# A change to a kernel

A Trainium2 kernel in raw Bass. Each change is traced through the code before it is run; then its result is given, and at the end why.

## The inputs

From the reference program:

~~~python
D_MODEL = 1024
BATCH = 1
SEQ = 512
DEPTH = 1
CHUNK = 64
SG_BLOCK = 128
A_WIDTH = 1024
A_GROUPS = 8
A_GROUP_DIM = A_WIDTH // A_GROUPS
B_WIDTH = 1024
B_GROUPS = 8
CONV_WIDTH = 3
D_FF = 4 * D_MODEL
N_BRANCHES = 2
EPS = 1e-6
IN_COLS = 2 * A_WIDTH + 3 * B_WIDTH + N_BRANCHES * D_MODEL
Q_BLOCK = 128
SB_HEAD_DIM = 64
SB_HEADS = (D_MODEL // 2) // SB_HEAD_DIM
SB_WIDTH = SB_HEADS * SB_HEAD_DIM
GLA_HEADS = 4
GLA_DV = (D_MODEL // 2) // GLA_HEADS
GLA_DK = GLA_DV // 2
GLA_VWIDTH = GLA_HEADS * GLA_DV
GLA_KWIDTH = GLA_HEADS * GLA_DK
GLA_GATE_RANK = 16
GLA_TAU = 16.0
MIX_WIDTH = SB_WIDTH + GLA_VWIDTH
D_FF_2 = 2816
N_MOD = 6
IN_SPLITS = (SB_WIDTH, SB_WIDTH, SB_WIDTH,
             GLA_KWIDTH, GLA_KWIDTH, GLA_VWIDTH,
             GLA_VWIDTH, GLA_GATE_RANK)
IN_WIDTH = sum(IN_SPLITS)
_drawn_inputs = setup_inputs
def setup_inputs(seed=0):
    out = dict(first_inputs(seed))
    for name, value in second_inputs(seed + 1).items():
        if name != "x":
            out[name + "_2"] = value
    return out
def setup_inputs(seed=0):
    import zlib
    import numpy as np
    out = dict(_drawn_inputs(seed))
    spreads = {}
    factors = {'b_gate': 8.0,
     'g_norm1_2': 2.686,
     'g_gla_out_2': 6.492,
     'g_norm2_2': 3.897,
     'b_conv_2': 8.0,
     'g_final_2': 2.878}
    for name, (base, spread) in spreads.items():
        noise = np.random.default_rng([zlib.crc32(name.encode()), seed]).standard_normal(out[name].shape)
        drawn = base * np.exp(spread * noise) if base else spread * noise
        out[name] = __import__('jax').numpy.asarray(drawn.astype(out[name].dtype))
    for name, factor in factors.items():
        out[name] = (out[name] * factor).astype(out[name].dtype)
    return out
~~~

## The kernel

This version passes the check below. Parts that the changes do not touch are left out, as marked.

~~~python
from contextlib import ExitStack
import concourse.bass as bass
from concourse import mybir
P = 128
S = 512
D = 1024
KT = D // P
UNIT = 256
NBLK = S // P
EPS = 1e-6
F2 = 2816
SB_HEADS, SB_DIM = 8, 64
GLA_HEADS, DK, DV, CHUNK = 4, 64, 128, 64
NCH = S // CHUNK
RANK = 16
# ... lines 16 to 30 left out
MADE = {}
# ... lines 32 to 41 left out
ADA = 3 * P
HEADS_AT_ONCE = 2
PARTS = 4
ITEMS = [[(2, 0), (3, 2 * P)], [(1, 0)], [(0, 0)]]
# ... lines 46 to 53 left out
def mixer_schedule():
    attend = {(8, 0): 0, (9, 0): 1, (10, 1): 2, (11, 2): 3, (13, 0): 4, (14, 2): 5, (17, 0): 6, (17, 3): 7, (18, 3): 8,
              (19, 3): 9, (20, 3): 10, (21, 3): 11, (22, 3): 12, (23, 3): 13}
    others = {(9, 2): [("k_dec", 0)], (9, 3): [("turn_k", 0)], (10, 2): [("k_dec", 1)], (10, 3): [("turn_k", 1)],
              (11, 1): [("turn_gv", 0)], (12, 1): [("turn_gv", 1)], (13, 1): [("turn_gv", 2)], (14, 1): [("turn_gv", 3)],
              (15, 0): [("kv", 0)], (15, 2): [("kv", 1)], (16, 0): [("kv", 2)], (16, 2): [("kv", 3)],
              (19, 1): [("o", 0)], (20, 0): [("o", 1)], (20, 1): [("ms", 0)], (20, 2): [("ms", 1)],
              (21, 0): [("o", 2)], (21, 1): [("o", 3)], (21, 2): [("ms", 2)], (22, 0): [("ms", 3)],
              (22, 1): [("gated", 0), ("gated", 1)]}
    order = [("tile", 0)]
# ... lines 64 to 75 stand in the diff
                if step < N_ITEMS:
                    order.append(("z", step))
                    shaped.append(step)
                if 1 <= step <= N_ITEMS:
                    order.append(("tri", step - 1))
                if step >= 2:
                    order.append(("pv", step - 2))
    order += [("gated", 2), ("gated", 3)]
    return order
MIXER = mixer_schedule()
AUX2 = {e: n for n, e in enumerate(e for e in MIXER if e[0] in ("turn_v", "fg", "turn_k", "turn_gv", "kv", "o", "ms"))}
def item(m):
    pair, kind = m // len(ITEMS), m % len(ITEMS)
    blocks = [(i, P * i, S - P * i, c0) for i, c0 in ITEMS[kind]]
    return pair, kind, blocks, sum(width for _, _, width, _ in blocks)
def build(nc, a, out):
    ctx = ExitStack()
    with ctx:
        def sb(name, cols, dt=F32, parts=P):
            return ctx.enter_context(nc.sbuf_tensor(name, [parts, cols], dt))
        def sem(name):
            return ctx.enter_context(nc.semaphore(name))
# ... lines 98 to 106 stand in the diff
        raw = [sb(f"raw{j}", KT * UNIT) for j in range(2)]
        w_hi = [sb(f"weights_hi{k}", KT * P, F32R) for k in range(4)]
        w_lo = [sb(f"weights_lo{k}", KT * P, F32R) for k in range(4)]
        x = sb("x_features", KT * S)
        gates = sb("gates", KT * S)
        kept = sb("kept", KT * S)
        mixw = sb("mix_weights", 8 * P)
        mixb = sb("mix_bias", 8 * P)
        table = sb("vector_table", 512)
# ... lines 116 to 128 stand in the diff
        raw_gf = sb("raw_gf", KT * RANK)
        ident = sb("identity", P)
        ones = sb("ones", P)
# ... lines 132 to 139 stand in the diff
            return ctx.enter_context(nc.psum_tensor(name, [P, n * S], F32))[:, :]
        ps = [banks(f"bank{k}", 1) for k in range(2)]
        two_banks, two_aux = banks("bank23", 2), banks("aux01", 2)
# ... lines 143 to 148 stand in the diff
        gate_e = [under_hi0[:, (6 + p) * S:(7 + p) * S] for p in range(2)]
        states = under_hi0[:, 4 * S:8 * S]
        k_tok = under_lo0[:, 4 * S:6 * S]
        gf_t = yb[0:RANK, S:2 * S]
# ... lines 153 to 158 stand in the diff
        vec_rows = shared[:, 0:4 * P]
        ws_rows = kept[:, 1024:2048]
        ssum3 = yb[:, 2 * S:3 * S]
        one = ones[:, 0:1]
        sq3 = [yb[:, S:2 * S], yb[:, 3 * S:4 * S]]
        scaled = [tA[0][:, :], tA[1][:, :], gk[0], gk[1]]
        mean_w, eps_sq = (columns2[:, n:n + 1] for n in range(2))
# ... lines 166 to 173 stand in the diff
            sem(n) for n in ("vec_loaded", "late_loaded", "ws_loaded", "small_loaded"))
        x_loaded = [sem(f"x_loaded{c}") for c in range(4)]
        consts, masks_begun = sem("consts"), sem("masks_begun")
        rows_turned, table_kept, ws_turned, ws_kept, x_turned, x_kept = (
            sem(n) for n in ("rows_turned", "table_kept", "ws_turned", "ws_kept", "x_turned", "x_kept"))
        c_ready, gain2_done = sem("c_ready"), sem("gain2_done")
        raw_landed = [sem(f"raw_landed{j}") for j in range(2)]
        w_hi_done, w_lo_done, tile_done = sem("w_hi_done"), sem("w_lo_done"), sem("tile_done")
        bank_read = [sem(f"bank_read{k}") for k in range(4)]
        value, act_hi, operand = sem("value"), sem("act_hi"), sem("operand")
        sq_done, sum_added, sq3_done, sum3_added, norm_summed, rms_done, inv_done, norm_spread = (
            sem(n) for n in ("sq_done", "sum_added", "sq3_done", "sum3_added", "norm_summed", "rms_done", "inv_done",
                             "norm_spread"))
        v_turned, v_kept, v_sumsq, v_rms, v_inv, v_normed = (
            sem(n) for n in ("v_turned", "v_kept", "v_sumsq", "v_rms", "v_inv", "v_normed"))
        mixed, mix_biased, tap0, tap1, tap2 = (sem(n) for n in ("mixed", "mix_biased", "tap0", "tap1", "tap2"))
        ada_landed, ada_step, ada_turned, mod_done = (sem(n) for n in ("ada_landed", "ada_step", "ada_turned", "mod_done"))
        silu_done = sem("silu_done")
        n2_rms_kept = sem("n2_rms_kept")
        aux2_filled, aux2_read = sem("aux2_filled"), sem("aux2_read")
        gf_hi, gf_lo = sem("gf_hi"), sem("gf_lo")
        g_abs, g_exp, g_log, g_sp, g_cum, g_rest, g_dec, k_dec, g_state, o_sq, g_inv, g_scaled = (
# ... lines 196 to 203 stand in the diff
        block = ctx.enter_context(nc.Block())
        F = FIRST
        MIX_Q = F["w2"]
        LAST_K = (F2 - 2 * D) // P
        mixer_columns = [2 * S, 2 * S + UNIT, 0, S, 3 * S + UNIT, 4 * S, 4 * S + UNIT, UNIT, S + UNIT, 3 * S,
                         5 * S, 5 * S + UNIT]
        def heads(buf, c0, width):
            return buf.rearrange("p (e n) -> p e n", e=HEADS_AT_ONCE)[:, :, c0:c0 + width]
        def diagonals(buf, kind):
            if kind == 0:
                return buf.rearrange("p (e b n) -> p e b n", e=HEADS_AT_ONCE, n=2 * P)[:, :, :, 0:P]
            return heads(buf, 0, P)
        def mix_slot(kind):
            t = MIX_TILE[kind]
            return bank_read[t % 4], MIX_Q + t // 4 + 1
# ... lines 219 to 226 left out
        def _(sp):
            xt = a["x"][0].rearrange("(b p) n -> p b n", p=P)
            for c in range(4):
                cs = slice(c * 2 * P, (c + 1) * 2 * P)
                sp.dma_start(gates[:, :].rearrange("p (b n) -> p b n", b=NBLK)[:, :, cs], xt[:, :, cs])\
                  .then_inc(x_loaded[c], 16)
            def unit(q, j, w, row_tile, column, k_tiles=KT):
                if not (isinstance(q, int) and q == 0):
                    sp.wait_ge(w_lo_done, 4 * (q - 1) + 2 * j + 2)
                sp.dma_start(raw[j][:, 0:k_tiles * UNIT].rearrange("p (k n) -> p k n", n=UNIT),
                             rows(w)[:, bass.ds(row_tile, k_tiles), bass.ds(column, UNIT)])\
                  .then_inc(raw_landed[j], 16)
            def columns(q0, w, c0, n=2):
                with sp.Fori(0, n) as i:
# ... lines 241 to 256 left out
            with sp.Fori(0, 4) as c:
                for part in range(2):
                    with sp.Fori(0, 2) as i:
# ... lines 260 to 269 left out
            with sp.Fori(0, 2) as c:
                with sp.Fori(0, 4) as i:
                    for j in range(2):
                        unit(F["mlp"] + 6 * c + i, j, w_up, 0, D * c + UNIT * i + F2 * j)
                with sp.Fori(0, 2) as i:
# ... lines 275 to 281 left out
                    unit(F["last_down"] + i, j, w_down, 2 * KT, 2 * UNIT * i + UNIT * j, LAST_K)
            ov = out[0].rearrange("(b p) n -> p b n", p=P)
            gv = gates[:, :].rearrange("p (b n) -> p b n", b=NBLK)
            for half in range(2):
                sp.wait_ge(out_kept, 4 * (half + 1))
                sp.dma_start(ov[:, :, half * S:(half + 1) * S], gv[:, :, half * S:(half + 1) * S])\
                  .then_inc(out_written, 16)
            sp.wait_ge(out_written, 32)
        @block.gpsimd
        def _(pool):
            pool.memset(ident[:, :], 0.0).then_inc(masks_begun, 1)
            pool.memset(neg_tri[:, :], -1.0).then_inc(masks_begun, 1)
            pool.memset(before[:, :], 1.0).then_inc(masks_begun, 1)
# ... lines 295 to 301 stand in the diff
            pool.memset(ones[:, :], 1.0).then_inc(consts, 1)
            pool.memset(mean_w, 1.0 / D).then_inc(consts, 1)
            pool.memset(eps_sq, EPS * EPS).then_inc(consts, 1)
            pool.memset(mean_h[:, :], 1.0 / DV).then_inc(consts, 1)
            pool.memset(neg_one[:, :], -1.0).then_inc(consts, 1)
            pool.memset(epsc[:, :], EPS).then_inc(consts, 1)
            pool.dma_start(ws_rows.rearrange("p (g j) -> p g j", g=8),
                           a["w_s"][0].rearrange("g i j -> i g j")).then_inc(ws_loaded, 16)
            pool.dma_start(mixb[:, :], a["b_s"][0].rearrange("g i -> (g i)").partition_broadcast(P)).then_inc(small_loaded, 16)
            pool.dma_start(wfg, a["w_fg2_2"][0]).then_inc(small_loaded, 16)
            pool.dma_start(raw_gf[:, :].rearrange("p (k n) -> p k n", n=RANK),
                           rows(a["w_in_2"][0])[:, :, 6 * S:6 * S + RANK]).then_inc(small_loaded, 16)
            with pool.Fori(0, 16) as piece:
                pool.wait_ge(ada_step, 1 + KT * piece)
                pool.dma_start(ada_raw.rearrange("p (k n) -> p k n", n=ADA),
                               rows(a["w_ada_2"][0])[:, :, bass.ds(ADA * piece, ADA)]).then_inc(ada_landed, 16)
            for m in range(N_ITEMS):
                pool.wait_ge(w_exp, m + 1)
                e = diagonals(E[m % 3], m % len(ITEMS))
                pool.affine_select(out=e, in_=e, compare_op=ALU.is_gt, fill=0.0, base=0,
                                   pattern=[[0, n] for n in e.shape[1:-1]] + [[1, P]],
                                   channel_multiplier=-1).then_inc(w_masked, 1)
        @block.tensor
        def _(pe):
            def stream(q, tiles, op, ready=None, k_tiles=KT, first=0, last=None, free=None, bank=None):
                last = k_tiles if last is None else last
                if first == 0:
                    for k in tiles:
# ... lines 330 to 332 left out
                        elif not (isinstance(q, int) and q == 0):
                            pe.wait_ge(bank_read[k], q)
                a_hi, a_lo = OP[op]
                for kt in range(first, last):
# ... lines 337 to 339 left out
                    for k in tiles:
# ... lines 341 to 344 left out
                        mm = pe.matmul(dst[:, :], wl, ah, start=False, stop=(kt == k_tiles - 1))
                        if kt == k_tiles - 1:
                            mm.then_inc(tile_done, 1)
# ... lines 348 to 351 left out
            def made(base):
                return lambda kt: pe.wait_ge(operand, base + kt + 1)
# ... lines 354 to 356 left out
            def ada_turn(piece):
                pe.wait_ge(ada_step, 1 + KT * piece)
                for m in range(3):
                    mm = pe.matmul(aux[3][:, bass.ds(3 * piece + m, 1)], acc[:, m * P:(m + 1) * P], one,
                                   start=True, stop=True)
                mm.then_inc(ada_turned, 1)
# ... lines 363 to 368 left out
            def turn(dst, src, signal):
                for b in range(NBLK):
                    mm = pe.transpose(dst[:, b * P:(b + 1) * P], src[:, b * P:(b + 1) * P], ident[:, :])
                mm.then_inc(signal, 1)
            def sum_squares(norm):
                if norm == "between":
                    pe.wait_ge(sum_added, summed(norm, 9))
                    for b in range(NBLK):
                        mm = pe.matmul(aux[0][:, b:b + 1], ssum[:, b * P:(b + 1) * P], mean_w, start=True, stop=True)
                    mm.then_inc(norm_summed, 1)
# ... lines 379 to 385 left out
                for b in range(NBLK):
                    pe.matmul(aux[0][:, b:b + 1], sums[:, b * P:(b + 1) * P], mean_w, start=(b == 0), stop=False,
                              skip_group_check=True)
# ... lines 389 to 392 left out
                for b in range(NBLK):
                    mm = pe.matmul(aux[0][:, b:b + 1], last[:, b * P:(b + 1) * P], mean_w, start=False,
                                   stop=(b == NBLK - 1), skip_group_check=True)
                mm.then_inc(norm_summed, 1)
            def spread_rms(norm, bank=1):
                pe.wait_ge(inv_done, NORM[norm] + 1)
                for b in range(NBLK):
                    mm = pe.matmul(aux[bank][:, b * P:(b + 1) * P],
                                   rms[:, NBLK + b:NBLK + b + 1].to_broadcast([P, P]), ident[:, :], start=True, stop=True)
                mm.then_inc(norm_spread, 1)
            pe.wait_ge(consts, 9)
            for d in range(KT):
# ... lines 405 to 408 left out
                for b in range(NBLK):
                    mm = pe.transpose(X_BANKS[d % 4][:, b * P:(b + 1) * P],
# ... lines 411 to 415 left out
            for g in range(8):
# ... lines 417 to 419 left out
                mm = pe.transpose(bank[:, g % 4 * P:(g % 4 + 1) * P], ws_rows[:, g * P:(g + 1) * P], ident[:, :])
# ... lines 421 to 428 left out
            def mix(g):
# ... lines 430 to 434 left out
                for b in range(NBLK):
                    mm = pe.matmul(aux[g % 2][:, b * P:(b + 1) * P], kept[:, b * D + g * P:b * D + (g + 1) * P],
# ... lines 437 to 452 left out
            for g, n in ((1, 78), (2, P), (3, 3 * F2T - P + F2T)):
                mm = pe.transpose(aux[2][:, g * P:g * P + n], vec_rows[0:n, g * P:(g + 1) * P], ident[0:n, 0:n])
# ... lines 455 to 463 left out
            def ff_quad(c, part, i, piece=None):
                base = MADE["n2"] if part == 0 else MADE["ff"] + KT * c
# ... lines 466 to 495 left out
            def fill(event, work):
# ... lines 497 to 499 left out
            def turn_into_aux2(src):
                for b in range(NBLK):
                    mm = pe.transpose(aux[2][:, b * P:(b + 1) * P], src[:, b * P:(b + 1) * P], ident[:, :])
                return mm
            def low_rank():
                pe.wait_ge(gf_lo, 1)
                for kt in range(KT):
# ... lines 507 to 510 left out
                    mm = pe.matmul(aux[2][0:RANK, :], wl, ah, start=False, stop=(kt == KT - 1))
                return mm
            def chunk_products(r):
                pair, par = r // 2, r % 2
                half = slice(par * CHUNK, (par + 1) * CHUNK)
                for b in range(NBLK):
                    for e in range(2):
                        h = 2 * pair + e
                        mm = pe.matmul(aux[2][e * DK:(e + 1) * DK, b * P:(b + 1) * P],
# ... lines 520 to 522 left out
            def read_states(h):
                part = slice(h % 2 * DK, (h % 2 + 1) * DK)
                for n in range(NCH):
                    st = (h // 2 * NCH + n) * DV
                    mm = pe.matmul(aux[2][:, n * CHUNK:(n + 1) * CHUNK], states[part, st:st + DV],
# ... lines 528 to 531 left out
            for event in MIXER:
# ... lines 533 to 544 left out
                elif kind == "turn_v":
                    pe.wait_ge(*mix_slot(("v", n)))
                    fill(event, lambda: turn_into_aux2(tb(n % 2)))
                elif kind == "turn_gv":
                    pe.wait_ge(*mix_slot(("gv", n)))
                    fill(event, lambda: turn_into_aux2(tb(n % 2)))
                elif kind == "fg" and n == 0:
                    fill(event, low_rank)
                elif kind == "fg":
                    if n == 1:
                        pe.wait_ge(small_loaded, 48)
                    fill(event, lambda: pe.matmul(aux[2][:, :], wfg[:, (n - 1) * P:n * P], gf_t, start=True, stop=True))
                elif kind == "turn_k":
                    pe.wait_ge(k_dec, n + 1)
                    fill(event, lambda: turn_into_aux2(gate_y[n]))
                elif kind == "kv":
                    fill(event, lambda: chunk_products(n))
                elif kind == "o":
                    pe.wait_ge(g_state, (NCH - 1) * (n // 2 + 1))
                    pe.wait_ge(*mix_slot(("gq", n // 2)))
                    fill(event, lambda: read_states(n))
                elif kind == "ms":
                    pe.wait_ge(o_sq, n + 1)
                    fill(event, lambda: pe.matmul(aux[2][:, :], mean_h[:, :], tb(n % 2), start=True, stop=True))
                elif kind == "z":
                    pair, which, blocks, width = item(n)
                    if which == 0:
                        pe.wait_ge(*mix_slot(("k", pair)))
                    if n >= 2:
                        pe.wait_ge(w_exp, n - 1)
                    q_t, k_t = tile(gates, pair), tile(gates, 4 + pair)
                    for i, t0, cols, c0 in blocks:
                        for e in range(HEADS_AT_ONCE):
                            part = slice(e * SB_DIM, (e + 1) * SB_DIM)
                            mm = pe.matmul(Z[n % 2][:, e * S + c0:e * S + c0 + cols], k_t[part, t0:t0 + P], q_t[part, t0:S],
                                           start=(c0 == 0), stop=True, skip_group_check=True)
# ... lines 581 to 601 stand in the diff
                    pe.wait_ge(w_masked, n + 1)
                    if n == 0:
                        pe.wait_ge(aux2_read, AUX2[("turn_v", 3)] + 1)
                        pe.wait_ge(x_kept, 2 * KT)
                    if which == 0 and pair > 0:
                        pe.wait_ge(attn_lo, pair)
                    for i, t0, cols, c0 in blocks:
                        for e in range(HEADS_AT_ONCE):
                            h = HEADS_AT_ONCE * pair + e
                            mm = pe.matmul(aux[3][e * SB_DIM:(e + 1) * SB_DIM, t0:S],
                                           v_tok[:, i * S + h * SB_DIM:i * S + (h + 1) * SB_DIM],
                                           E[n % 3][:, e * S + c0:e * S + c0 + cols], start=(which == 0 and c0 == 0),
                                           stop=True, skip_group_check=True)
                    mm.then_inc(pv_done, 1)
# ... lines 616 to 620 left out
            for k in range(4):
                pe.wait_ge(bank_read[k], F["out2"])
# ... lines 623 to 636 left out
            for n in range(KT):
                pe.wait_ge(value, VALUED["final"] + n + 1)
# ... lines 639 to 642 left out
        def _(act):
            def weights(q, k, k_tiles=KT):
# ... lines 645 to 648 left out
                src = raw[k // 2][:, 0:k_tiles * UNIT].rearrange("p (k n) -> p k n", n=UNIT)
                act.activation(w_hi[k][:, 0:k_tiles * P].rearrange("p (k n) -> p k n", n=P),
                               src[:, :, k % 2 * P:(k % 2 + 1) * P], ACT.Copy).then_inc(w_hi_done, 1)
            def round_operand(op, n, src, shift=None):
                if shift is None:
                    act.activation(tile(OP[op][0], n), src, ACT.Copy).then_inc(act_hi, 1)
                else:
                    act.activation(tile(OP[op][0], n), src, ACT.Identity, bias=shift).then_inc(act_hi, 1)
# ... lines 657 to 659 left out
            def norm(name, op, shift=None, meanwhile=None, preload=True):
# ... lines 661 to 667 left out
                if op is not None:
                    for n in range(KT):
                        act.wait_ge(value, VALUED[name] + n + 1)
# ... lines 671 to 682 left out
            act.wait_ge(consts, 9)
# ... lines 684 to 746 left out
            def scale_last_tap(n, q, k):
                act.wait_ge(bank_read[k], q + 1)
                act.activation(tile(gates, n), tA[k % 2][:, :], ACT.Copy, scale=col(C_CONV + 2 * KT + n)).then_inc(tap0, 1)
            def projected(n, q, k):
                act.wait_ge(value, VALUED["pb"] + n + 1)
                round_operand(0, n, tA[k % 2][:, :])
            def square_x(name):
                def work(n, q, k):
                    act.wait_ge(bank_read[k], q + 1)
# ... lines 756 to 758 left out
            def square_and_round_x(n, q, k):
                act.wait_ge(bank_read[k], q + 1)
                act.wait_ge(sum_added, 9 * SUM["n2"] + n)
                act.activation(tb(k % 2), tile(x, n), ACT.Square).then_inc(sq_done, 1)
                act.activation(tile(OP[1][0], n), tile(x, n), ACT.Copy, scale=col(C_NFF + n)).then_inc(act_hi, 1)
            def keep_rms(name):
                act.wait_ge(norm_spread, NORM[name] + 1)
                act.activation(spread[:, :], aux[1][:, :], ACT.Copy).then_inc(n2_rms_kept, 1)
# ... lines 767 to 769 left out
            phase("cg", lambda n, q, k: act.activation(tile(gates, n), ps[k][:, :], ACT.Copy).then_inc(bank_read[k], 1))
# ... lines 771 to 777 left out
            def first_layer(c):
                with act.Fori(0, 2) as i:
                    for k in range(4):
# ... lines 781 to 784 left out
                        act.wait_ge(bank_read[k], q + 1)
                        act.activation(tA[k % 2][:, :], tb(k % 2), ACT.Square).then_inc(value, 1)
                        act.wait_ge(value, VALUED["ff"] + n + 1)
# ... lines 788 to 798 left out
            for n in range(KT):
                q, k = F["ff"] + 14 + n // 4, n % 4
                act.wait_ge(bank_read[k], q + 1)
# ... lines 802 to 808 left out
            def low_rank_weights():
                act.activation(hi0[:, 0:KT * RANK], raw_gf[:, :], ACT.Copy).then_inc(gf_hi, 1)
                weights(MIX_Q, 3)
            norm("n3", 1, 0, low_rank_weights, preload=False)
            for event in MIXER:
# ... lines 814 to 818 left out
                if kind == "tile":
                    q, k = MIX_Q + n // 4, n % 4
                    what, m = MIX_TILES[n]
                    src = ps[n % 2][:, :]
# ... lines 823 to 826 left out
                    if what in ("v", "gv"):
                        if m >= 2:
                            act.wait_ge(aux2_filled, AUX2[("turn_" + what, m - 2)] + 1)
                        act.activation(tb(m % 2), src, ACT.Copy).then_inc(bank_read[k], 1)
                    elif what == "q":
                        act.activation(tile(gates, m), src, ACT.Copy, scale=SB_DIM ** -0.5).then_inc(bank_read[k], 1)
                    elif what == "k":
                        act.activation(tile(gates, 4 + m), src, ACT.Copy).then_inc(bank_read[k], 1)
                    elif what == "gq":
                        act.activation(gq[m], src, ACT.Copy, scale=DK ** -0.5).then_inc(bank_read[k], 1)
# ... lines 837 to 848 stand in the diff
                elif kind == "fg" and n > 0:
                    p = n - 1
                    act.wait_ge(g_abs, p + 1)
                    act.activation(gate_e[p], gate_e[p], ACT.Exp, scale=-1.0).then_inc(g_exp, 1)
                    act.wait_ge(g_exp, p + 1)
                    act.activation(gate_e[p], gate_e[p], ACT.Ln, bias=one).then_inc(g_log, 1)
                    act.wait_ge(g_rest, p + 1)
                    act.activation(decay[:, p * NCH:(p + 1) * NCH], gate_e[p][:, CHUNK - 1:S:CHUNK], ACT.Exp,
                                   scale=-1.0 / TAU).then_inc(g_dec, 1)
                    act.activation(gate_y[p], gate_y[p], ACT.Exp, scale=-1.0 / TAU).then_inc(g_dec, 1)
                elif kind == "o":
# ... lines 860 to 863 left out
                elif kind == "ms":
# ... lines 865 to 867 left out
                    act.activation(tb(n % 2), tb(n % 2), ACT.Exp, scale=-0.5).then_inc(g_inv, 1)
                elif kind == "gated":
                    act.wait_ge(value, VALUED["gla"] + n + 1)
                    round_operand(0, 4 + n, scaled[n])
                elif kind == "z":
                    e = heads(E[n % 3], 0, item(n)[3])
                    act.wait_ge(z_low, n + 1)
# ... lines 875 to 885 stand in the diff
                    act.wait_ge(pv_done, n + 1)
                    act.activation(tile(hi0, pair), aux[3][:, :], ACT.Copy).then_inc(attn_hi, 1)
            act.preload_act_table(ACT.Sqrt)
            for n in range(KT):
                q, k = F["out2"] + n // 4, n % 4
                square_x("n4")(n, q, k)
                if n < KT - 1:
                    weights(q + 1, k)
            norm("n4", 1, 3 * KT, lambda: weights(F["mlp"], 3), preload=False)
            def up_tile(q, k, val, n, conv_count, silu_count, value_count):
                ct = val if k < 2 else F2T // 2 + val
                act.activation(yb[:, k * S:(k + 1) * S], ps[k][:, :], ACT.Identity, bias=col(C_BCONV + ct),
                               scale=col(C_WCONV + 2 * F2T + ct)).then_inc(tap0, 1)
                return ct
            def up(q, i, c0, value_base, k_next=KT):
                for k in range(4):
# ... lines 902 to 904 left out
                    if k >= 2:
                        act.wait_ge(bank_read[k], q + 1)
                        act.activation(tb(k - 2), yb[:, k * S:(k + 1) * S], ACT.Silu).then_inc(silu_done, 1)
                        act.wait_ge(value, value_base + k - 1)
# ... lines 909 to 924 left out
            for n in range(KT):
                act.wait_ge(out_turned, n + 1)
                act.activation(gates[:, :].rearrange("p (b n) -> p b n", b=NBLK)[:, :, n * P:(n + 1) * P],
                               aux[2 + n % 2][:, :].rearrange("p (b n) -> p b n", b=NBLK), ACT.Copy).then_inc(out_kept, 1)
        @block.vector
        def _(dve):
            def weights(q, k, k_tiles=KT):
                dve.wait_ge(w_hi_done, 4 * q + k + 1)
                src = raw[k // 2][:, 0:k_tiles * UNIT].rearrange("p (k n) -> p k n", n=UNIT)
                dve.tensor_tensor(w_lo[k][:, 0:k_tiles * P].rearrange("p (k n) -> p k n", n=P),
                                  src[:, :, k % 2 * P:(k % 2 + 1) * P],
                                  w_hi[k][:, 0:k_tiles * P].bitcast(F32).rearrange("p (k n) -> p k n", n=P),
                                  ALU.subtract).then_inc(w_lo_done, 1)
            def rest(op, n, src, made_before, shift=None, settle=True):
                dve.wait_ge(act_hi, made_before + 1)
                hi, lo = tile(OP[op][0], n).bitcast(F32), tile(OP[op][1], n)
                if shift is None:
                    dve.tensor_tensor(lo, src, hi, ALU.subtract).then_inc(operand, 1)
                else:
                    dve.scalar_tensor_tensor(out=lo, in0=src, scalar=shift, in1=hi, op0=ALU.add,
                                             op1=ALU.subtract).then_inc(operand, 1)
                if settle:
                    dve.wait_ge(operand, made_before + 1)
            def clear_sum():
                dve.memset(ssum[:, :], 0.0).then_inc(sum_added, 1)
            def add_square(name, n, slot):
# ... lines 951 to 953 left out
                dve.tensor_tensor(ssum[:, :], ssum[:, :], tb(slot), ALU.add).then_inc(sum_added, 1)
# ... lines 955 to 960 left out
            def norm(name, op, gain, shift=None, meanwhile=None):
                invert_rms(name, meanwhile)
                def split(n):
                    rest(op, n, tA[n % 2][:, :], MADE[name] + n, None if shift is None else mod[:, shift + n:shift + n + 1])
                for n in range(KT):
                    if op is None and n >= 2:
                        dve.wait_ge(out_turned, n - 1)
                    dve.scalar_tensor_tensor(out=tA[n % 2][:, :], in0=tile(x, n), scalar=gain(n), in1=aux[1][:, :],
                                             op0=ALU.mult, op1=ALU.mult).then_inc(value, 1)
# ... lines 970 to 989 left out
            for g in range(2):
                src = aux[2 + g][:, :].rearrange("p (g i) -> p g i", g=4)
# ... lines 992 to 1037 left out
            def ada(piece, kts):
# ... lines 1039 to 1041 left out
                for kt in kts:
                    src = ada_raw[:, kt * ADA:(kt + 1) * ADA]
# ... lines 1044 to 1148 left out
            def modulation():
# ... lines 1150 to 1159 left out
                dve.tensor_tensor(scales[:, 0:KT], scales[:, 0:KT], col(C_NFIN, KT), ALU.mult).then_inc(mod_done, 1)
# ... lines 1161 to 1174 left out
            dve.tensor_tensor(lo0[:, 0:KT * RANK], raw_gf[:, :], hi0[:, 0:KT * RANK].bitcast(F32),
                              ALU.subtract).then_inc(gf_lo, 1)
# ... lines 1177 to 1179 left out
            def softplus_gate(p, event):
                y, e = gate_y[p], gate_e[p]
                dve.wait_ge(aux2_filled, AUX2[event] + 1)
                dve.tensor_scalar(y, aux[2][:, :], col(C_BFG + p), -1.0, ALU.add, ALU.mult).then_inc(aux2_read, 1)
                dve.wait_ge(aux2_read, AUX2[event] + 1)
                dve.scalar_tensor_tensor(out=e, in0=y, scalar=-1.0, in1=y, op0=ALU.mult, op1=ALU.max).then_inc(g_abs, 1)
# ... lines 1186 to 1189 left out
                dve.tensor_tensor_scan(e, spread[:, :], y, 0.0, ALU.mult, ALU.add).then_inc(g_cum, 1)
                dve.wait_ge(g_cum, p + 1)
                ev = e.rearrange("p (c s) -> p c s", s=CHUNK)
                dve.tensor_tensor(y.rearrange("p (c s) -> p c s", s=CHUNK),
                                  ev[:, :, CHUNK - 1:CHUNK].to_broadcast([P, NCH, CHUNK]), ev,
                                  ALU.subtract).then_inc(g_rest, 1)
            for event in MIXER:
# ... lines 1197 to 1201 left out
                if kind == "tile":
# ... lines 1203 to 1205 left out
                    if 2 <= n < 6:
                        for d in range(2 * n - 4, 2 * n - 2):
                            dve.scalar_tensor_tensor(out=tile(x, d), in0=tile(x, d), scalar=col(C_NFIN + d),
                                                     in1=aux[3][:, :], op0=ALU.mult, op1=ALU.mult).then_inc(x_kept, 1)
                    if n == 4:
                        dve.memset(spread[:, :], 1.0).then_inc(reset_ready, 1)
                        dve.wait_ge(reset_ready, 1)
                        dve.memset(spread[:, 0:S:CHUNK], 0.0).then_inc(reset_ready, 1)
                elif kind == "turn_v":
                    keep_turned(event, v_tok.rearrange("p (b n) -> p b n", b=NBLK)[:, :, n * P:(n + 1) * P])
                elif kind == "turn_gv":
                    keep_turned(event, gv_tok.rearrange("p (b n) -> p b n", b=NBLK)[:, :, n * P:(n + 1) * P])
                elif kind == "k_dec":
                    dve.wait_ge(g_dec, 2 * n + 2)
                    dve.wait_ge(*mix_slot(("gk", n)))
                    dve.tensor_tensor(gate_y[n], gk[n], gate_y[n], ALU.mult).then_inc(k_dec, 1)
                elif kind == "turn_k":
                    keep_turned(event, k_tok.rearrange("p (b n) -> p b n", b=NBLK)[:, :, n * P:(n + 1) * P])
                elif kind == "fg" and n == 0:
                    dve.wait_ge(aux2_filled, AUX2[event] + 1)
                    dve.tensor_copy(gf_t, aux[2][0:RANK, :]).then_inc(aux2_read, 1)
                elif kind == "fg":
                    softplus_gate(n - 1, event)
                elif kind == "kv":
                    pair, par = n // 2, n % 2
                    dve.wait_ge(aux2_filled, AUX2[event] + 1)
                    dst = states[:, pair * NCH * DV:(pair + 1) * NCH * DV].rearrange("p (b c n) -> p b c n", c=2, n=DV)
                    dve.tensor_copy(dst[:, :, par, :], aux[2][:, :].rearrange("p (b n) -> p b n", b=NBLK)).then_inc(aux2_read, 1)
                    if par == 1:
                        dve.wait_ge(aux2_read, AUX2[event] + 1)
                        for c in range(1, NCH):
                            st = (pair * NCH + c) * DV
                            if c > 1:
                                dve.wait_ge(g_state, (NCH - 1) * pair + c - 1)
                            dve.scalar_tensor_tensor(out=states[:, st:st + DV], in0=states[:, st - DV:st],
                                                     scalar=decay[:, pair * NCH + c:pair * NCH + c + 1],
                                                     in1=states[:, st:st + DV], op0=ALU.mult, op1=ALU.add).then_inc(g_state, 1)
                elif kind == "o":
                    dve.wait_ge(o_sq, n + 1)
                    dve.tensor_scalar(scaled[n], aux[2][:, :], col(C_GGLA + n), None, ALU.mult).then_inc(aux2_read, 1)
                elif kind == "ms":
                    dve.wait_ge(g_inv, n + 1)
                    dve.tensor_tensor(scaled[n], scaled[n], tb(n % 2), ALU.mult).then_inc(g_scaled, 1)
                elif kind == "gated":
                    dve.wait_ge(g_scaled, n + 1)
# ... lines 1251 to 1257 stand in the diff
                    dve.wait_ge(z_done, n + 1)
                    if n >= 3:
                        dve.wait_ge(pv_done, n - 2)
                    dve.tensor_scalar(heads(E[n % 3], 0, width), heads(Z[n % 2], 0, width), Z_BOUND, None,
                                      ALU.min).then_inc(z_low, 1)
                elif kind == "sp":
                    pair, which, blocks, width = item(n)
                    e = heads(E[n % 3], 0, width)
                    dve.wait_ge(z_log, n + 1)
                    dve.tensor_tensor(e, heads(Z[n % 2], 0, width), e, ALU.max).then_inc(sp_raw, 1)
                    dve.wait_ge(sp_raw, n + 1)
                    d = diagonals(E[n % 3], which)
                    mask = before[:, :].unsqueeze(1)
                    if which == 0:
                        mask = mask.unsqueeze(1)
                    dve.tensor_tensor(d, d, mask.to_broadcast(list(d.shape)), ALU.mult).then_inc(sp_done, 1)
                    dve.wait_ge(sp_done, n + 1)
                    if which == 0:
                        if pair > 0:
                            dve.wait_ge(tri_done, n - 1)
                        dve.tensor_copy(heads(later[1], 0, P), heads(E[n % 3], 0, P)).then_inc(later_done, 1)
                        dve.tensor_tensor(heads(later[1], P, P), heads(E[n % 3], P, P), heads(E[n % 3], 2 * P, P),
                                          ALU.add).then_inc(later_done, 1)
                    elif which == 1:
                        dve.wait_ge(later_done, 4 * pair + 2)
                        if pair > 0:
                            dve.wait_ge(tri_done, n - 1)
# ... lines 1285 to 1290 stand in the diff
                    dve.tensor_tensor(tile(lo0, pair), aux[3][:, :], tile(hi0, pair).bitcast(F32),
                                      ALU.subtract).then_inc(attn_lo, 1)
            clear_sum()
            def grow_scaled(s):
                def work(n, q, k):
                    dve.scalar_tensor_tensor(out=tile(x, n), in0=ps[k][:, :], scalar=scales[:, bass.ds(s * KT + n, 1)],
                                             in1=tile(x, n), op0=ALU.mult, op1=ALU.add).then_inc(bank_read[k], 1)
                return work
# ... lines 1299 to 1301 left out
            def up(q, i, c0, done, made_base, k_next=KT):
                for k in range(4):
                    ct = c0 + k % 2 + (F2T // 2 if k >= 2 else 0)
                    y = yb[:, k * S:(k + 1) * S]
                    dve.wait_ge(tap0, KT + 4 * done + k + 1)
                    dve.scalar_tensor_tensor(out=y[:, 1:S], in0=ps[k][:, 0:S - 1], scalar=col(C_WCONV + F2T + ct),
                                             in1=y[:, 1:S], op0=ALU.mult, op1=ALU.add).then_inc(tap1, 1)
                    dve.wait_ge(tap1, KT + 4 * done + k + 1)
                    dve.scalar_tensor_tensor(out=y[:, 2:S], in0=ps[k][:, 0:S - 2], scalar=col(C_WCONV + ct),
                                             in1=y[:, 2:S], op0=ALU.mult, op1=ALU.add).then_inc(bank_read[k], 1)
                    weights(q + 1, k, k_next)
                    if k >= 2:
                        dve.wait_ge(silu_done, 2 * done + k - 1)
                        dve.wait_ge(bank_read[k - 2], q + 1)
                        dve.tensor_tensor(tA[k - 2][:, :], yb[:, (k - 2) * S:(k - 1) * S], tb(k - 2),
                                          ALU.mult).then_inc(value, 1)
# ... lines 1318 to 1356 left out
~~~

## The check

Each version is built for the chip and then run in the instruction-level simulator with its race detector on. The run must end, and the outputs must be finite and agree with the reference within bounds. A version can fail by a data race, a semaphore race, a deadlock, NaN or inf, wrong values, a read of memory that it has not written, or a refusal by the build. The simulator fills memory that was never written with NaN and refuses most reads of bytes that still belong to an earlier tile.

## Change 1, to the kernel above

~~~diff
--- before.py
+++ after.py
@@ -64,12 +64,15 @@
     for t in range(1, 4):
         order += [("tile", t), ("turn_v", t - 1)]
     order += [("tile", 4), ("turn_v", 3), ("fg", 0), ("tile", 5), ("fg", 1), ("tile", 6), ("fg", 2), ("tile", 7)]
-    shaped = []
+    shaped, split = [], []
     for t in range(8, 24):
         for part in range(PARTS):
             order.append(("part", (t, part * KT // PARTS, (part + 1) * KT // PARTS)))
+            if split:
+                order.append(("lo", split.pop()))
             if shaped:
-                order.append(("sp", shaped.pop()))
+                split.append(shaped.pop())
+                order.append(("sp", split[0]))
             order += others.get((t, part), [])
             step = attend.get((t, part))
             if step is not None:
@@ -98,9 +101,17 @@
         scratch = ExitStack()
         under_hi0 = scratch.enter_context(nc.sbuf_tensor("under_hi0", [P, KT * S], F32))
         under_lo0 = scratch.enter_context(nc.sbuf_tensor("under_lo0", [P, KT * S], F32))
+        scores_r = scratch.enter_context(nc.sbuf_tensor("scores_low", [P, 6 * S], F32R))
+        yb_r = scratch.enter_context(nc.sbuf_tensor("scores_high", [P, 4 * S], F32R))
+        ssum_r = scratch.enter_context(nc.sbuf_tensor("later_low", [P, S], F32R))
+        spread_r = scratch.enter_context(nc.sbuf_tensor("later_high", [P, S], F32R))
         scratch.close()
         hi0 = sb("operand_hi0", KT * S, F32R)
         lo0 = sb("operand_lo0", KT * S, F32R)
+        shared = sb("ada_or_attention", 6 * S)
+        yb = sb("conv_or_gate", 4 * S)
+        ssum = sb("square_sums", S)
+        spread = sb("inverse_rms_diagonals", S)
         hi1 = sb("operand_hi1", KT * S, F32R)
         lo1 = sb("operand_lo1", KT * S, F32R)
         OP = [(hi0, lo0), (hi1, lo1)]
@@ -116,13 +127,9 @@
         mod = sb("modulation", NMOD * KT)
         scales = sb("mod_scales", 4 * KT)
         cvec = sb("c_silu", KT)
-        ssum = sb("square_sums", S)
-        spread = sb("inverse_rms_diagonals", S)
         rms = sb("rms_by_token", 2 * NBLK)
         tA = [sb(f"value{j}", S) for j in range(2)]
         tB = sb("evacuated", 2 * S)
-        yb = sb("conv_or_gate", 4 * S)
-        shared = sb("ada_or_attention", 6 * S)
         acc = sb("ada_sums", ADA)
         stat = sb("v_stats", 3 * NBLK)
         decay = sb("decay", 2 * NCH)
@@ -132,8 +139,8 @@
         columns2 = sb("mean_columns", 2)
         gain2 = sb("gain_of_two_norms", KT)
         mean_h = sb("mean_of_head", P)
-        neg_one = sb("minus_ones", P)
-        neg_tri = sb("minus_lower_triangle", P)
+        neg_one = sb("minus_ones", P, F32R)
+        neg_tri = sb("minus_lower_triangle", P, F32R)
         before = sb("key_before_query", P)
         epsc = sb("eps", 1)
         def banks(name, n):
@@ -143,6 +150,8 @@
         ps += [two_banks[:, k * S:(k + 1) * S] for k in range(2)]
         aux = [two_aux[:, k * S:(k + 1) * S] for k in range(2)] + [banks(f"aux{k}", 1) for k in (2, 3)]
         Z = [two_aux, two_banks]
+        def tile(buf, n):
+            return buf[:, bass.ds(n * S, S)]
         gq = [mixw[:, p * S:(p + 1) * S] for p in range(2)]
         gk = [mixb[:, p * S:(p + 1) * S] for p in range(2)]
         gate_y = [under_hi0[:, (4 + p) * S:(5 + p) * S] for p in range(2)]
@@ -153,6 +162,12 @@
         wfg = yb[0:RANK, 0:2 * P]
         E = [shared[:, 2 * j * S:2 * (j + 1) * S] for j in range(3)]
         later = [None, ssum[:, :], under_lo0[:, 6 * S:6 * S + 6 * P]]
+        E_lo = [scores_r[:, 2 * j * S:2 * (j + 1) * S] for j in range(3)]
+        E_hi = yb_r[:, 0:2 * S]
+        later_lo = [None, ssum_r[:, :], lo0[:, 6 * S:6 * S + 6 * P]]
+        later_hi = [None, spread_r[:, :], yb_r[:, 2 * S:2 * S + 6 * P]]
+        GG = [tile(gates, n) for n in (0, 1, 4, 5)]
+        GG_PAIRS = [gates[:, c * S:(c + 2) * S] for c in (0, 4)]
         ada_raw = shared[:, 0:KT * ADA]
         v_tok = kept[:, 0:4 * S]
         gv_tok = kept[:, 4 * S:8 * S]
@@ -166,8 +181,6 @@
         def tb(j):
             return tB[:, j * S:(j + 1) * S]
         X_BANKS = [aux[3], ps[3], ps[2], ps[1]]
-        def tile(buf, n):
-            return buf[:, bass.ds(n * S, S)]
         def col(c, n=1):
             return table[:, bass.ds(c, n)]
         vec_loaded, late_loaded, ws_loaded, small_loaded = (
@@ -196,8 +209,9 @@
             sem(n) for n in ("g_abs", "g_exp", "g_log", "g_sp", "g_cum", "g_rest", "g_dec", "k_dec", "g_state",
                              "o_sq", "g_inv", "g_scaled"))
         reset_ready, gate_done = sem("reset_ready"), sem("gate_done")
-        z_done, z_low, z_exp, z_log, sp_raw, sp_done, tri_done, w_exp, w_masked, pv_done, later_done = (
-            sem(n) for n in ("z_done", "z_low", "z_exp", "z_log", "sp_raw", "sp_done", "tri_done", "w_exp",
+        z_done, z_low, z_exp, z_log, sp_raw, sp_done, sp_hi, sp_lo, later_rounded, later_split, tri_done, w_exp, w_masked, pv_done, later_done = (
+            sem(n) for n in ("z_done", "z_low", "z_exp", "z_log", "sp_raw", "sp_done", "sp_hi", "sp_lo", "later_rounded",
+                             "later_split", "tri_done", "w_exp",
                              "w_masked", "pv_done", "later_done"))
         attn_hi, attn_lo = sem("attn_hi"), sem("attn_lo")
         out_turned, out_kept, out_written = sem("out_turned"), sem("out_kept"), sem("out_written")
@@ -295,7 +309,7 @@
             pool.wait_ge(masks_begun, 3)
             pool.affine_select(out=ident[:, :], in_=ident[:, :], compare_op=ALU.not_equal, fill=1.0, base=0,
                                pattern=[[-1, P]], channel_multiplier=1).then_inc(consts, 1)
-            pool.affine_select(out=neg_tri[:, :], in_=neg_tri[:, :], compare_op=ALU.is_ge, fill=0.0, base=0,
+            pool.affine_select(out=neg_tri[:, :], in_=neg_tri[:, :].bitcast(F32), compare_op=ALU.is_ge, fill=0.0, base=0,
                                pattern=[[-1, P]], channel_multiplier=1).then_inc(consts, 1)
             pool.affine_select(out=before[:, :], in_=before[:, :], compare_op=ALU.is_gt, fill=0.0, base=0,
                                pattern=[[1, P]], channel_multiplier=-1).then_inc(consts, 1)
@@ -581,21 +595,23 @@
                     mm.then_inc(z_done, 1)
                 elif kind == "tri":
                     pair, which, blocks, width = item(n)
-                    sp, zb = E[n % 3], Z[n % 2]
-                    pe.wait_ge(sp_done, n + 1)
+                    halves, zb = (E_hi, E_lo[n % 3]), Z[n % 2]
+                    pe.wait_ge(sp_lo, n + 1)
                     for e in range(HEADS_AT_ONCE):
-                        pe.matmul(zb[:, e * S:e * S + width], neg_tri[:, :], sp[:, e * S:e * S + width],
-                                  start=False, stop=True, skip_group_check=True)
+                        for sp in halves:
+                            pe.matmul(zb[:, e * S:e * S + width], neg_tri[:, :], sp[:, e * S:e * S + width],
+                                      start=False, stop=True, skip_group_check=True)
                     if which > 0:
-                        pe.wait_ge(later_done, 4 * pair + 2 * which)
+                        pe.wait_ge(later_split, 2 * pair + which)
                     for e in range(HEADS_AT_ONCE):
                         if which == 0:
-                            old, cols = sp[:, e * S + 2 * P:e * S + 3 * P], P
+                            cols, old = P, [sp[:, e * S + 2 * P:e * S + 3 * P] for sp in halves]
                         else:
                             cols = (which + 1) * P
-                            old = later[which][:, e * cols:(e + 1) * cols]
-                        mm = pe.matmul(zb[:, e * S + P:e * S + P + cols], neg_one[:, :], old,
-                                       start=False, stop=True, skip_group_check=True)
+                            old = [sp[:, e * cols:(e + 1) * cols] for sp in (later_hi[which], later_lo[which])]
+                        for sp in old:
+                            mm = pe.matmul(zb[:, e * S + P:e * S + P + cols], neg_one[:, :], sp,
+                                           start=False, stop=True, skip_group_check=True)
                     mm.then_inc(tri_done, 1)
                 elif kind == "pv":
                     pair, which, blocks, width = item(n)
@@ -837,12 +853,12 @@
                     elif what == "gk":
                         act.activation(gk[m], src, ACT.Copy).then_inc(bank_read[k], 1)
                     else:
-                        act.activation(yb[:, m * S:(m + 1) * S], src, ACT.Copy).then_inc(bank_read[k], 1)
+                        act.activation(GG[m], src, ACT.Copy).then_inc(bank_read[k], 1)
                     weights(q + 1, k)
                     if what == "gg" and m % 2 == 1:
                         for g in (m - 1, m):
                             act.wait_ge(*mix_slot(("gg", g)))
-                        y = yb[:, (m - 1) * S:(m + 1) * S]
+                        y = GG_PAIRS[m // 2]
                         act.activation(y, y, ACT.Silu).then_inc(gate_done, 1)
                         if m == 1:
                             act.preload_act_table_set("natural_log_exp_and_others")
@@ -875,11 +891,22 @@
                     act.activation(e, e, ACT.Exp).then_inc(z_exp, 1)
                     act.wait_ge(z_exp, n + 1)
                     act.activation(e, e, ACT.Ln, bias=one).then_inc(z_log, 1)
+                elif kind == "sp":
+                    width = item(n)[3]
+                    act.wait_ge(sp_done, n + 1)
+                    if n >= 1:
+                        act.wait_ge(tri_done, n)
+                    act.activation(heads(E_hi, 0, width), heads(E[n % 3], 0, width), ACT.Copy).then_inc(sp_hi, 1)
+                elif kind == "lo":
+                    pair, which, blocks, width = item(n)
+                    if which < 2:
+                        act.wait_ge(later_done, 4 * pair + 2 * which + 2)
+                        if pair > 0:
+                            act.wait_ge(tri_done, n - 1)
+                        act.activation(later_hi[which + 1], later[which + 1], ACT.Copy).then_inc(later_rounded, 1)
                 elif kind == "tri":
                     pair, which, blocks, width = item(n)
                     act.wait_ge(tri_done, n + 1)
-                    if which < 2:
-                        act.wait_ge(later_done, 4 * pair + 2 * which + 2)
                     act.activation(heads(E[n % 3], 0, width), heads(Z[n % 2], 0, width), ACT.Exp).then_inc(w_exp, 1)
                 elif kind == "pv" and n % len(ITEMS) == 2:
                     pair = n // len(ITEMS)
@@ -1251,7 +1278,7 @@
                     dve.wait_ge(gate_done, n // 2 + 1)
                     if n == 2:
                         dve.wait_ge(tri_done, N_ITEMS)
-                    dve.tensor_tensor(scaled[n], scaled[n], yb[:, n * S:(n + 1) * S], ALU.mult).then_inc(value, 1)
+                    dve.tensor_tensor(scaled[n], scaled[n], GG[n], ALU.mult).then_inc(value, 1)
                     rest(0, 4 + n, scaled[n], MADE["gla"] + n)
                 elif kind == "z":
                     width = item(n)[3]
@@ -1285,6 +1312,15 @@
                         dve.tensor_copy(heads(later[2], 0, P), heads(E[n % 3], 0, P)).then_inc(later_done, 1)
                         dve.tensor_tensor(heads(later[2], P, 2 * P), heads(E[n % 3], P, 2 * P), heads(later[1], 0, 2 * P),
                                           ALU.add).then_inc(later_done, 1)
+                elif kind == "lo":
+                    pair, which, blocks, width = item(n)
+                    dve.wait_ge(sp_hi, n + 1)
+                    dve.tensor_tensor(heads(E_lo[n % 3], 0, width), heads(E[n % 3], 0, width),
+                                      heads(E_hi.bitcast(F32), 0, width), ALU.subtract).then_inc(sp_lo, 1)
+                    if which > 0:
+                        dve.wait_ge(later_rounded, 2 * pair + which)
+                        dve.tensor_tensor(later_lo[which], later[which], later_hi[which].bitcast(F32),
+                                          ALU.subtract).then_inc(later_split, 1)
                 elif kind == "pv" and n % len(ITEMS) == 2:
                     pair = n // len(ITEMS)
                     dve.wait_ge(attn_hi, pair + 1)
~~~

### Trace

1. The diff, in order.
   - Schedule: adds an event ("lo", m) one part after ("sp", m), through the list `split`.
   - Allocation: F32R aliases `scores_r`, `yb_r`, `ssum_r` and `spread_r`. `shared`, `yb`, `ssum` and `spread` move to follow `lo0`.
   - `neg_one` and `neg_tri` become F32R. `tile` moves up.
   - New names: `E_lo`, `E_hi`, `later_lo`, `later_hi`, `GG`, `GG_PAIRS`.
   - Four new semaphores: `sp_hi`, `sp_lo`, `later_rounded`, `later_split`.
   - Pool: the `affine_select` input is bitcast.
   - PE tri: hi and lo matmuls, with waits on `sp_lo` and `later_split`.
   - ACT: gg evacuates into `gates`. New "sp" and "lo" branches appear, and tri loses its `later_done` wait.
   - DVE: gated reads `GG`, and a "lo" branch is added.

2. Do the aliases match? The scratch order is 8S, 8S, 6S, 4S, S, S. After `scratch.close()` the order is hi0 8S, lo0 8S, shared 6S, yb 4S, ssum S, spread S. The sizes pair one to one, so `E_lo[j]` sits on `E[j]`, `later_lo[1]` on `later[1]`, and lo0[6S:6S+6P] on under_lo0[6S:6S+6P]. The four tensors only moved, so SBUF growth is nil. `later_hi[2]` ends at 2S+6P = 1792 of 2048 columns and starts where `E_hi` ends, at 1024.

3. Schedule by hand. z 0 is at (8,0), sp 0 at (8,1), lo 0 at (8,2), and tri 0 at step 1, (9,0). The closest steps are three parts apart, for example (17,0) to (17,3): z 6 at (17,0), sp 6 at (17,1), lo 6 at (17,2), tri 6 at (17,3). Last: z 11 at (21,3), sp 11 at (22,0), lo 11 at (22,1), tri 11 at (22,3). `split` is popped before each append, so `split[0]` is the fresh item and nothing is left over. Every lo m precedes tri m and sp m+1.

4. Who else owns `yb` when `E_hi` is first written? `wfg` and `gf_t` lie in columns 0:2S and are read by PE in fg 1 and fg 2, before tile 7. ACT's first `E_hi` write waits `sp_done` 1, which follows `z_done` 1, which PE raises after those matmuls. The Trainium skill's tensor-engine page says matmuls complete in program order. gg no longer touches `yb`. This closes.

5. Is `spread` free for `later_hi[1]`? It holds the reset mask read by `tensor_tensor_scan(e, spread...)` in fg 1 and fg 2. DVE waits `g_cum` after each scan, and ACT's first write at lo 0 waits `later_done` 2 from the later sp 0. Closed.

6. Does `GG` overwrite live q or k? `GG` uses gates tiles 0, 1, 4 and 5, which are q and k of pairs 0 and 1. `mixer_columns` puts 5*S last, so gg is tiles 20 to 23. The last z of pair 1 is item 5, at (14,2). ACT passes `tri_done` 6 at step 6, (17,0), and PE issued that tri after z 5. Tiles 2, 3, 6 and 7, used by pairs 2 and 3, are untouched. `GG_PAIRS[m // 2]` gives 0:2S for m=1 and 4S:6S for m=3, matching `GG`. DVE's read waits `gate_done`.

7. `E_hi` has one buffer. ACT's sp n waits `tri_done` n, so PE tri n-1 has read it. That tri waited `sp_lo` n, so DVE's lo n-1 read is over too. For n=0 no wait is needed. For n=5 the wait is 5 and for n=11 it is 11. The source E is complete, because `sp_done` n+1 covers the diagonal mask and the mask's own input wait covers the rest.

8. In-place write of `E_lo`. Readers of raw E are ACT (closed by `sp_hi` n+1) and the DVE copies into `later`. The DVE copies are earlier on the same queue. The Trainium skill states a strict FIFO for VectorE, and its vector-engine page says a next op that is held starts only after the pipe empties; that page warns only about read after write. A write behind an earlier read streams in order, and here the wait for ACT's rounding stands between them. The output coincides exactly with in0, so no shifted overlap arises.

9. The `later` chain. Pair 0: sp 0 makes `later[1]` (`later_done` 2). ACT lo 0 waits 4*0+0+2 = 2 and rounds it, giving `later_rounded` 1. sp 1 reads raw `later[1]` to form `later[2]` (`later_done` 4). DVE lo 1 waits `later_rounded` 1 and only then overwrites `later[1]` with the low part, giving `later_split` 1. PE tri 1 waits 2*0+1 = 1. ACT lo 1 waits 4 and rounds `later[2]`, giving `later_rounded` 2. DVE lo 2 waits 2, and PE tri 2 waits `later_split` 2. Pair 3: lo 9 waits `later_done` 14, DVE lo 10 waits `later_rounded` 7, tri 11 waits `later_split` 8. Totals are 8 and 8, so the counts agree.

10. Reuse across pairs. ACT lo 3 rewrites `later_hi[1]`, whose last reader is tri 1. The wait `tri_done` n-1 = 2 covers it. lo 4 rewrites `later_hi[2]`, last read by tri 2, under a wait of 3. DVE sp 3 and sp 4 use the same bounds for the raw buffers. Both heads of `later` are fully written before the whole-tile Copy: 0:P and P:2P, or 0:P and P:3P.

11. The removed ACT tri wait guarded E against DVE's `later` reads. ACT's lo n performs the same `later_done` wait for which < 2 and precedes tri n. For which = 2 no `later` copy exists.

12. Is there a cycle? In list order, ACT sp n needs DVE sp n (earlier in the same event) and tri n-1. DVE lo n needs ACT sp n and ACT lo n-1. PE tri n needs DVE lo n. Each wait points to an earlier event, or to a prior stage of the same event, and PE does not block on the sp or lo events.

13. PE operands. `neg_tri`, `neg_one`, `E_hi`, `E_lo`, `later_hi` and `later_lo` are all F32R on both sides. Widths are 384 or 512, and 128, 256 or 384 for the second group, within one bank. Starts e*cols are 256 for which=1 and 384 for which=2, matching the `heads` layout of 2P and 3P. All accumulate with start=False onto z's bits. Z is free of DVE reads, since `sp_lo` follows `sp_raw`. Minus ones and zeros are exact, and hi plus lo restores the sum closely, so values should hold.

14. Build legality. DVE subtracts take two SBUF inputs starting at partition 0, and ACT Copy into F32R is the form `w_hi` already has. Pool now memsets an F32R tile and runs `affine_select` with an F32R output. The Trainium skill does not say whether the builder accepts these, and no printed line refuses them. They remain the residual doubt.

15. Tail. `clear_sum()` overwrites `ssum` after DVE's gated 2 waits `tri_done` N_ITEMS. The same wait protects lo0 tiles 6 and 7 from `rest(0, 4 + n, ...)`. ACT's `yb` writes in `up` come after its tri 11 wait.

16. No fault was found. The riskiest new access is the in-place low half of `later[1]` at DVE lo 1, since the raw values feed both `later[2]` and ACT's rounding. It is closed by queue order behind sp 1 and by `dve.wait_ge(later_rounded, 2 * pair + which)`. A pass is forecast, with the F32R memset on Pool as the main doubt.

Verdict before the run: it passes the check (chance of passing: 85 in 100).

### Result

The version was refused by the build.

~~~text
AssertionError: memset: ap has dtype dt.float32r, which MEMSET cannot write (the compiler back end fails NEFF generation with NCC_IXCG864, an ISA check); memset a float32 bitcast of the access pattern instead, ap.bitcast(dt.float32), which fills it with the constant's float32 bits (a float32r matmul truncates the low 12 mantissa bits of whatever the tile holds)
  line 1390, in kernel: build(nc, aps, out)
  line 304, in build: @block.gpsimd
  line 307, in _: pool.memset(neg_tri[:, :], -1.0).then_inc(masks_begun, 1)
~~~

## Trying a fix

The build stops at `pool.memset(neg_tri[:, :], -1.0)`, line 307: the access pattern is float32r, a dtype that MEMSET cannot write. The change set this off by declaring `neg_tri` and `neg_one` with F32R while leaving their memsets as they were for F32 tiles. Step 14 raised this as a doubt and left it open. `pool.memset(neg_one[:, :], -1.0)` has the same slip, hidden because `neg_tri` comes first. A repair can fill both tiles through a float32 view and keep them F32R for the hi and lo matmuls. Bitcasting at the two memsets does that; redeclaring the tiles F32 would undo the operand type that the change needs. Minus one has a zero mantissa, so truncating the low 12 mantissa bits leaves it exact.

~~~diff
--- before.py
+++ after.py
@@ -305,5 +305,5 @@
         def _(pool):
             pool.memset(ident[:, :], 0.0).then_inc(masks_begun, 1)
-            pool.memset(neg_tri[:, :], -1.0).then_inc(masks_begun, 1)
+            pool.memset(neg_tri[:, :].bitcast(F32), -1.0).then_inc(masks_begun, 1)
             pool.memset(before[:, :], 1.0).then_inc(masks_begun, 1)
             pool.wait_ge(masks_begun, 3)
@@ -318,5 +318,5 @@
             pool.memset(eps_sq, EPS * EPS).then_inc(consts, 1)
             pool.memset(mean_h[:, :], 1.0 / DV).then_inc(consts, 1)
-            pool.memset(neg_one[:, :], -1.0).then_inc(consts, 1)
+            pool.memset(neg_one[:, :].bitcast(F32), -1.0).then_inc(consts, 1)
             pool.memset(epsc[:, :], EPS).then_inc(consts, 1)
             pool.dma_start(ws_rows.rearrange("p (g j) -> p g j", g=8),
~~~

Both memsets now write float32 bits into the same bytes, with the same increments of `masks_begun` and `consts`, so no wait count or space total moves. The `affine_select` on `neg_tri` already reads a float32 view but still writes F32R; a refusal there could have been hidden, as could a race in the new split chain. The counts in the trace hold for that chain, so a pass is the likelier outcome. Chance of passing: 82 in 100.

The patched version failed with a data race.

~~~text
RaceCondition: Single-core race (core 0)
WRITE(scores_low) without proper synchronization with prior op READ(ada_or_attention) which is DVE instruction #625, but this WRITE is only synchronized with DVE instructions through #624.
Prior Instruction I-8865 : DVE TensorCopy wait:S[sp_done]>=1 out=[dt.float32@square_sums_set:[[512, 128], [256, 2], [1, 128]]] in=[dt.float32@ada_or_attention_set:[[3072, 128], [512, 2], [1, 128]]]  update:S[later_done]++1
Current Instruction I-8868 : DVE TensorTensor wait:S[sp_hi]>=1 out=[dt.float32r@scores_low_set:[[3072, 128], [512, 2], [1, 384]]] in=[dt.float32@ada_or_attention_set:[[3072, 128], [512, 2], [1, 384]], dt.float32@scores_high_set:[[2048, 128], [512, 2], [1, 384]]] op=AluOpType.subtract  update:S[sp_lo]++1
~~~

### A second try, on top of the first

The memset refusal is gone; a race that it hid now shows. Step 8 wrongly relied on queue order. DVE instruction #625 (I-8865) is the copy of `heads(E[n % 3], 0, P)` into `later[1]` and only increments `later_done`. I-8868 writes `E_lo[n % 3]` over the same bytes after `sp_hi` 1, which stems from `sp_done`, raised before that copy; DVE is known complete only through #624. The next add into `later[1]` reads E too, as does the pair for which = 1. Likewise, in lo 1 `later_lo[1]` overwrites what sp 1's add reads, and `later_rounded` 1 does not cover it. One DVE wait for `later_done` 4 * pair + 2 * which + 2, in "lo" for which < 2, covers all of these. Item 2 copies nothing.

~~~diff
--- before.py
+++ after.py
@@ -1316,4 +1316,6 @@
                     pair, which, blocks, width = item(n)
                     dve.wait_ge(sp_hi, n + 1)
+                    if which < 2:
+                        dve.wait_ge(later_done, 4 * pair + 2 * which + 2)
                     dve.tensor_tensor(heads(E_lo[n % 3], 0, width), heads(E[n % 3], 0, width),
                                       heads(E_hi.bitcast(F32), 0, width), ALU.subtract).then_inc(sp_lo, 1)
~~~

Each pair raises `later_done` twice in sp of which 0 and twice in which 1, so lo 0 waits for 2, lo 1 for 4 and lo 10 for 16, all raised earlier on the same queue; no cycle arises. Writes to `E_lo` and `later_lo[1]` then follow completed reads. What remains is a further unordered pair later in the kernel, or a semaphore race on `later_rounded`, whose increments do not wait for DVE. A pass is likelier. Chance of passing: 77 in 100.

The patched version passed the check.

The run confirms that the memset refusal and the reported race are gone; the patched version was not run on a chip. The patch cures the fault and keeps the split into high and low parts. The `neg_one` bitcast and the `later[1]` cover were not tested alone. False: `later_rounded` increments "do not wait for DVE"; ACT first waits `later_done`, which DVE raises.

## Why change 1 failed

The build's rule decides the refusal: MEMSET cannot write float32r. Both memset lines stand in the passing kernel too, where declarations without a dtype argument made the tiles ordinary float32. The `affine_select` keeps its F32R output in the patched version, which passed, so that form was no obstacle.

The second run gives a second rule. The race check takes an earlier DVE read as done only when a wait or an explicit drain covers its completion; queue order alone does not satisfy it for a write over the bytes read.

Before the change no DVE instruction wrote `E` straight after these copies. ACT overwrote it in tri, after its own `later_done` wait. The raw `later` buffers were rewritten in the next pair: `tri_done` covered PE's reads, and DVE's `z_log` wait covered its own read of `later[1]`, since ACT raises that count after its `later_done` wait in tri.

On a chip. The build refuses this version, so no program exists and nothing reaches a chip.

The trace in hindsight. Step 14 went wrong. It reached the right place, "Pool now memsets an F32R tile", but left it as residual doubt because "no printed line refuses them", and the forecast still gave 85. Step 1 listed only the bitcast of the `affine_select` input. The unchanged memset lines, whose operand dtype the declarations altered, were never quoted. The diff itself gave a sign: it bitcasts `neg_tri` for one Pool instruction and leaves the two fills untouched.

Step 8 went wrong as well, as the second run shows. It let ACT's rounding stand between DVE's reads of `E` and the overwrite, without asking which event that rounding had waited for.

Step 16 leaned on the same order for `later[1]`. Step 9 had the counts that show the gap: `later_rounded` 1 needs only `later_done` 2, while the sum in sp 1 that reads `later[1]` raises 4. Step 11 replaced the removed wait for ACT alone, though DVE had become a writer of `E` at this point too.

To carry over. When a declaration changes a tile's dtype to float32r, list every instruction that writes the tile, unchanged lines included, and check each output dtype; MEMSET cannot write float32r, and the message's cure is to memset a float32 bitcast instead. When a compute write over bytes that others read is added, find for each earlier reader, those on the same engine included, a wait that cannot pass before that read is complete, or, for compute on the same engine, an explicit drain between the two. It may reach the writer through another engine.
